# Hybrid transformer with retention, cross-attention, modulated attention, convolution and routed experts

A Trainium2 kernel in Tile, and a series of changes to it. Each change is traced through the code, then its result is given.

The kernel takes 1024 token rows, in eight tiles of 128 that the traces call rows 0 to 7, through retention, cross-attention, an MLP, a second attention and convolution mixer, and 16 routed experts. Most weights arrive by DMA in `raw` tiles, are split into a high and a low F32R part, and feed three matmuls per product (`mm3`) that accumulate in one-bank PSUM tiles. Python loops unroll everything, and every pool has one buffer per tag, so a later tile of a tag waits until the earlier one is released. Rows that pass between phases go through DRAM tiles such as `x3_d` and `hf_d`, and the experts gather rows of `hf_d` and all but the last scatter-add into `x3_d`. Tile derives waits from the order in which the code reads and writes these tiles.

## The inputs

The reference program's inputs, by name, type and shape:

~~~text
x: float32 [1, 1024, 1024]
mem: float32 [1, 256, 1024]
positions: int32 [1, 1024]
norm_mix_w: float32 [1024]
w_in: float32 [1024, 2560]
conv_w: float32 [31, 512]
conv_b: float32 [512]
conv_ln_w: float32 [512]
conv_ln_b: float32 [512]
ret_gn_w: float32 [512]
w_out: float32 [1024, 1024]
norm_xattn_w: float32 [1024]
norm_mem_w: float32 [1024]
xq_w: float32 [1024, 1024]
xkv_w: float32 [1024, 2048]
xo_w: float32 [1024, 1024]
norm_mlp_w: float32 [1024]
mlp_up_w: float32 [1024, 4096]
mlp_down_w: float32 [4096, 1024]
norm_f_w: float32 [1024]
c_2: float32 [1, 1024]
ctx_2: float32 [1, 256, 1024]
c_ctx_2: float32 [1024]
w_ada_2: float32 [1, 1024, 6144]
b_ada_2: float32 [1, 6144]
g_mix_2: float32 [1, 1024]
w_in_2: float32 [1, 1024, 2304]
conv_w_2: float32 [1, 3, 512]
sink_2: float32 [1, 8]
w_out_2: float32 [1, 1024, 1024]
g_ffn_2: float32 [1, 1024]
w_router_2: float32 [1, 1024, 16]
w_gate_2: float32 [1, 16, 1024, 1024]
w_up_2: float32 [1, 16, 1024, 1024]
w_down_2: float32 [1, 16, 1024, 1024]
g_final_2: float32 [1024]
~~~

## The kernel

This version passes the check below. Parts that the changes do not touch are left out, as marked.

~~~python
import math
from contextlib import ExitStack
import numpy as np
import concourse.bass as bass
import concourse.tile as tile
from concourse import mybir
from concourse._compat import with_exitstack
F32 = mybir.dt.float32
F32R = mybir.dt.float32r
BF = mybir.dt.bfloat16
I32 = mybir.dt.int32
U32 = mybir.dt.uint32
AF = mybir.ActivationFunctionType
OP = mybir.AluOpType
AX = mybir.AxisListType
EPS = 1e-6
MLP_CHUNKS = [2, 2] + [4] * 7
D = 1024
S = 1024
HALF = 512
NEG = -1.0e30
INV_FREQ = [1.0, 0.5623413324356079, 0.3162277638912201, 0.17782793939113617,
            0.10000000149011612, 0.05623413249850273, 0.03162277489900589,
            0.017782794311642647, 0.009999999776482582, 0.005623413249850273,
            0.003162277629598975, 0.0017782794311642647, 0.0010000000474974513,
            0.000562341301701963, 0.0003162277571391314, 0.00017782794020604342]
@with_exitstack
def tile_kernel(ctx: ExitStack, tc: tile.TileContext, d, out, stop=None, dbg=None):
    nc = tc.nc
    pe, act, dve, pool = nc.tensor, nc.scalar, nc.vector, nc.gpsimd
    cst = ctx.enter_context(tc.tile_pool(name="cst", bufs=1))
    ty = ctx.enter_context(tc.tile_pool(name="ty", bufs=1))
    sb = ctx.enter_context(tc.tile_pool(name="sb", bufs=1))
    psum = ExitStack()
    ps = [psum.enter_context(tc.tile_pool(name="psA", bufs=1, space=bass.MemoryType.PSUM))]
    def new_psum(name):
        psum.close()
        ps[0] = psum.enter_context(tc.tile_pool(name=name, bufs=1, space=bass.MemoryType.PSUM))
    ctx.callback(psum.close)
    dr = ctx.enter_context(tc.tile_pool(name="dr", bufs=1, space=bass.MemoryType.DRAM))
    cnt = [0]
    def nm(s):
        cnt[0] += 1
        return f"{s}_{cnt[0]}"
    def R(i, shape, dt=F32, name="r"):
        return sb.tile(shape, dt, tag=f"R{i}", bufs=1, name=nm(name))
    def T(i, shape, dt=F32, name="t"):
        return sb.tile(shape, dt, tag=f"T{i}", bufs=1, name=nm(name))
    def B(i, name="b"):
        return ps[0].tile([128, 512], F32, tag=f"B{i}", bufs=1, name=nm(name))
    class Ring:
        def __init__(self, items):
            self.items, self.n = list(items), 0
        def __call__(self):
            self.n += 1
            return self.items[(self.n - 1) % len(self.items)]
    tn = {}
    ty.tile([128, 72], F32, name="pad")
    def tiny(shape, role=None, ring=32):
        n = tn.get(role, 0)
        tn[role] = n + 1
        return ty.tile(shape, F32, tag=f"y{role or ''}{n % ring}", bufs=1, name=nm("y"))
    cst.tile([128, 16], F32, name="pad")
    ident = cst.tile([128, 128], F32, name="ident")
    with tc.high_priority(offset=3900):
        nc.sync.dma_start(ident, d["ident"])
    small = cst.tile([128, 216], F32, name="small")
    with tc.high_priority(offset=3890):
        nc.sync.dma_start(small, d["small"])
    kc = cst.tile([128, 40], F32, name="kc")
# ... lines 71 to 80 left out
    invf = kc[:, 22:38]
    def bcast(t, src, n):
        nc.sync.dma_start(t, bass.AP(tensor=src.tensor, offset=src.offset, ap=[[0, 128], [1, n]]))
        return t
    def bc(i, src, n=1024):
        return bcast(R(i, [128, n], name="bc"), src, n)
    def split(hi, lo, src):
        act.activation(hi, src, AF.Copy)
        dve.tensor_sub(lo, src, hi.bitcast(F32))
    raw_ring = [Ring([("raw", i) for i in range(3)])]
    w_ring = [Ring(range(5))]
    def raw_unit(src):
        pre, i = raw_ring[0]()
        raw = sb.tile([128, 1024], F32, tag=f"{pre}{i}", bufs=1, name=nm("raw"))
        nc.sync.dma_start(raw, src)
        return raw
    def wunits(src, i0, n, ahead=1500):
        res = []
        with tc.high_priority(offset=ahead):
            for u in range(i0, i0 + n):
                raw = raw_unit(src[u])
                w = sb.tile([128, 2, 1024], F32R, tag=f"W{w_ring[0]()}", bufs=1, name=nm("w"))
                split(w[:, 0, :], w[:, 1, :], raw)
                res.append(w)
        return res
    def mm3(out_, l, r, first, last):
        pe.matmul(out_, l[0], r[0], start=first, stop=False)
        pe.matmul(out_, l[0], r[1], start=False, stop=False)
        pe.matmul(out_, l[1], r[0], start=False, stop=last)
    def tm_part(p, lhs, units, k0, first, last):
        n = 2 * len(units)
        for k in range(n):
            w = units[k // 2]
            o = (k % 2) * 512
            mm3(p, lhs(k0 + k), (w[:, 0, o:o + 512], w[:, 1, o:o + 512]), first and k == 0, last and k == n - 1)
    def tm_block(p, lhs, units):
        tm_part(p, lhs, units, 0, True, True)
    def fm_block(p, unit, rhs, n=512):
        for k in range(8):
            mm3(p[:, :n], (unit[:, 0, k * 128:(k + 1) * 128], unit[:, 1, k * 128:(k + 1) * 128]),
                rhs(k), k == 0, k == 7)
    def rsqrt_of(ss, scale, n=1, eps=EPS):
        v = tiny([128, n])
        dve.tensor_scalar(v, ss, scale, eps, op0=OP.mult, op1=OP.add)
        s = tiny([128, n])
        act.activation(s, v, AF.Sqrt)
        r = tiny([128, n])
        dve.reciprocal(r, s)
        a = tiny([128, n])
        dve.tensor_mul(a, r, r)
        dve.tensor_mul(a, a, v)
        dve.tensor_scalar(a, a, -0.5, 1.5, op0=OP.mult, op1=OP.add)
        r2 = tiny([128, n])
        dve.tensor_mul(r2, r, a)
        return r2
    junk = cst.tile([128, 1024], BF, name="junk")
    def sumsq(x):
        ss = tiny([128, 1])
        act.activation(junk, x, AF.Square, accum_out=ss)
        return ss
    def row_rstd(x):
        return rsqrt_of(sumsq(x), 1.0 / D)
    def unit_rows(x):
        dve.tensor_scalar(x, x, row_rstd(x), None, op0=OP.mult)
        return x
    junk2 = T(6, [128, 1024], BF, name="junk2")
    def unit_tiles(xs):
# ... lines 148 to 161 left out
        return xs
    def scaled(dst, x, r, gain):
        dve.scalar_tensor_tensor(dst, x, r, gain, op0=OP.mult, op1=OP.mult)
        return dst
    tmod = Ring([4, 5, 7])
    def evac_split(hi, lo, p, gain=None, shift=None):
        if gain is None:
            act.activation(hi, p, AF.Copy)
# ... lines 170 to 173 left out
        else:
# ... lines 175 to 178 left out
            dve.tensor_sub(lo, f, hi.bitcast(F32))
    def col(c, k):
        return None if c is None else c[:, k:k + 1]
    def to_fm(xs, regs, banks, name="hT", gain=None, shift=None):
        res = []
        for k, reg in enumerate(regs):
            p = B(banks(), "ptT")
            for j, x in enumerate(xs):
                pe.transpose(p[:, j * 128:(j + 1) * 128], x[:, k * 128:(k + 1) * 128], ident)
            h = R(reg, [128, 2, 512], F32R, name=name)
            evac_split(h[:, 0, :], h[:, 1, :], p, col(gain, k), col(shift, k))
            res.append(h)
        return res
    def fm_pairs(xs, regs, banks, gain, shift=None):
        res = []
        for kp in range(4):
# ... lines 195 to 206 left out
        return res
    def pair_rhs(hP, sl):
        def f(k):
            h = hP[k // 2]
            return (h[:, k % 2, 0, sl], h[:, k % 2, 1, sl])
        return f
    def fm_one(x, regs, banks, parts=(0, 1), res=None, gain=None, shift=None):
        res = {} if res is None else res
        for kp in parts:
# ... lines 216 to 230 left out
        def f(k):
            h = res[k // 4]
            o = (k % 4) * 128
            return (h[:, 0, o:o + 128], h[:, 1, o:o + 128])
        return f, res
    def tile_of(hT, t):
        half, j = divmod(t, 4)
        def f(k):
            h = hT[half][k]
            return (h[:, 0, j * 128:(j + 1) * 128], h[:, 1, j * 128:(j + 1) * 128])
        return f
    def half_of(hT, half):
        def f(k):
            h = hT[half][k]
            return (h[:, 0, :], h[:, 1, :])
        return f
    def rows(t, n=1):
        return slice(t * 128, (t + n) * 128)
    def dbg_store(name, ap, src):
        if dbg is not None and name in dbg:
            nc.gpsimd.dma_start(dbg[name][ap], src)
    def load(t, src):
        nc.sync.dma_start(t, src)
        return t
    def store(dst, t):
        nc.sync.dma_start(dst, t)
    def dram(shape, name, dt=F32):
        return dr.tile(shape, dt, name=name)
    H = {0: list(range(0, 8)), 1: list(range(8, 16))}
# ... lines 260 to 274 left out
    pos_i = cst.tile([128, 8], I32, name="pos_i")
    load(pos_i, d["positions"])
    posf = cst.tile([128, 8], F32, name="posf")
# ... lines 278 to 282 left out
    TWO_PI = 2 * math.pi
# ... lines 284 to 286 left out
    MAGIC = 12582912.0
    def turns(k, a, unit):
        dve.tensor_scalar(k, a, 1.0 / (TWO_PI * unit), MAGIC, op0=OP.mult, op1=OP.add)
        dve.tensor_scalar(k, k, MAGIC, unit, op0=OP.subtract, op1=OP.mult)
    def less(a, k, c):
        dve.scalar_tensor_tensor(a, k, -c, a, op0=OP.mult, op1=OP.add)
# ... lines 293 to 339 left out
    for t in range(8):
# ... lines 341 to 345 left out
        A = T(4 + 2 * (t % 2), [128, 512], name="rotA")
# ... lines 347 to 351 left out
        A = A.rearrange("p (g h f) -> p g h f", g=16, h=2)
# ... lines 353 to 359 left out
    def v_tile(t):
        p = B(pv_ring(), "v")
        tm_block(p, tile_of(hT, t), uv)
        r2 = T(tr2(), [128, 512], name="vt")
        act.activation(r2, p, AF.Copy)
        store(v_d[t], r2)
    M = load(R(21, [128, 8, 128], name="M"), d["decay"].rearrange("p (h i) -> p h i", h=8))
# ... lines 367 to 370 left out
    def retention(t):
# ... lines 372 to 386 left out
        PT = []
# ... lines 388 to 453 left out
    def rg_tile(t):
        p = B(pv_ring(), "rg")
        tm_block(p, tile_of(hT, t), ug)
        r2 = T(tr2(), [128, 512], name="rg")
        act.activation(r2, p, AF.Silu)
        store(qr_d[t][:, 1, :], r2)
# ... lines 460 to 466 left out
    H = {0: [0, 1, 2, 3, 8, 9, 10, 11], 1: [4, 5, 6, 7, 12, 13, 14, 15]}
    ptl = Ring([6, 7])
    zr = Ring([0, 1, 2, 3])
    def merged_ret(half):
        yr = [R(17 + 2 * half + i, [128, 2, 512], name="yr") for i in range(2)]
        for j in range(4):
            load(yr[j // 2][:, j % 2, :], yr_d[half * 4 + j])
        return to_fm([yr[j // 2][:, j % 2, :] for j in range(4)], H[half][:4], ptl, name="mT", gain=g_ret)
# ... lines 475 to 525 left out
    hxT = Ring([4, 5, 6, 7])
    def add_out(src, units_src, act_T, tiles, dst_d, name, hxr):
        for nb in range(2):
            uni = wunits(units_src, 4 * nb, 4)
            cs = slice(nb * 512, (nb + 1) * 512)
            for t in tiles:
                x = load(hxr(), src[rows(t), cs])
                p = B(pm(), "wo")
                tm_block(p, tile_of(act_T, t), uni)
                dve.tensor_add(x, p, x)
                store(dst_d[rows(t), cs], x)
                dbg_store(name, (rows(t), cs), x)
    def hx_place():
        return T(hxT(), [128, 512], name="hx")
    def normed(src, half, g, regs, hregs, name):
        xs = []
        for j in range(4):
            x = load(R(regs[j], [128, 1024], name="hin"), src[rows(half * 4 + j), :])
            xs.append(unit_rows(x))
        return to_fm(xs, hregs, pt, name=name, gain=g)
    h1_d = dram([1024, 1024], "h1_d")
    h2_d = dram([1024, 1024], "h2_d")
    HIN = [17, 18, 19, 20]
# ... lines 549 to 553 left out
    def xattn(half):
        oT = []
        for h in range(4):
# ... lines 557 to 565 left out
            for jp in range(2):
# ... lines 567 to 578 left out
                P = T(Pring(), [128, 2, 256], name="P")
                sm = tiny([128, 2])
                for jj in range(2):
                    act.activation(P[:, jj, :], p3[:, jj, :], AF.Exp, bias=nmx[:, jj:jj + 1], scale=1.0 / 16,
                                   accum_out=sm[:, jj:jj + 1])
                rs = tiny([128, 2])
                dve.reciprocal(rs, sm)
                for jj in range(2):
                    dve.tensor_scalar(P[:, jj, :], P[:, jj, :], rs[:, jj:jj + 1], None, op0=OP.mult)
                    Ps.append(P[:, jj, :])
            PT = []
            for m in range(2):
                p = B(pt(), "PT")
                for j in range(4):
                    pe.transpose(p[:, rows(j)], Ps[j][:, rows(m)], ident)
                pr = R([21, 23][m], [128, 2, 512], F32R, name="PT")
                evac_split(pr[:, 0, :], pr[:, 1, :], p)
                PT.append(pr)
            for b in range(2):
                p = B(pm(), "o")
                nb, c0 = divmod(h * 256 + b * 128, 512)
                for m in range(2):
                    vt = Vt[m, nb]
                    mm3(p, (vt[:, 0, c0:c0 + 128], vt[:, 1, c0:c0 + 128]), (PT[m][:, 0, :], PT[m][:, 1, :]),
                        m == 0, m == 1)
                o = R(H[1][2 * h + b], [128, 2, 512], F32R, name="oT")
                evac_split(o[:, 0, :], o[:, 1, :], p)
                oT.append(o)
        return {half: oT}
    oT = xattn(0)
    hq[1] = normed(h1_d, 1, g_x, HIN, H[0], "hq")
    add_out(h1_d, d["xo_tm"], oT, range(4), h2_d, "h2", hx_place)
    oT = xattn(1)
    hm = {}
    hm[0] = normed(h2_d, 0, g_mlp, HIN, H[0], "hm")
    add_out(h1_d, d["xo_tm"], oT, range(4, 8), h2_d, "h2", hx_place)
    hm[1] = normed(h2_d, 1, g_mlp, HIN, H[1], "hm")
    acc = [load(R(24 + t, [128, 1024], name="acc"), h2_d[rows(t), :]) for t in range(8)]
    mod_d = dram([4, 1024], "mod_d")
    mws = T(8, [128, 512], name="mws")
# ... lines 619 to 621 left out
    for o in range(2):
        for h in range(2):
            c = bcast(T(4 + 2 * o + h, [128, 512], name="crow"), d["c_rows"][o, h * 512:(h + 1) * 512], 512)
            act.activation(c, c, AF.Silu)
            crow[o, h] = c
    def mod_blocks(b0, n):
        for b in range(b0, b0 + n):
            raw = load(R(32, [128, 1024], name="wada"), d["w_ada"][b])
            for o in range(2 if b < 16 else 1):
                for h in range(2):
                    dve.tensor_tensor_reduce(out=mjunk, in0=raw[:, h * 512:(h + 1) * 512], in1=crow[o, h],
                                             op0=OP.mult, op1=OP.add, scale=1.0, scalar=0.0,
                                             accum_out=mpart[:, h, 48 * o + b:48 * o + b + 1])
    rr = Ring([0, 1])
    rv = Ring([2, 3])
    UT = {0: [16, 21, 22, 23], 1: [17, 18, 19, 20]}
    ch0 = 0
    for ch, fbs in enumerate(MLP_CHUNKS):
        uT = {0: [], 1: []}
        for fb in range(fbs):
            uni = wunits(d["up_fm"], ch0 + fb, 1)
            for half in range(2):
                p = B(pm(), "up")
                fm_block(p, uni[0], half_of(hm, half))
                r = T(rr(), [128, 512], name="relu")
                act.activation(r, p, AF.Relu)
                v = T(rv(), [128, 512], name="sq")
                act.activation(v, r, AF.Square)
                ut = R(UT[half][fb], [128, 2, 512], F32R, name="uT")
                dve.tensor_copy(ut[:, 0, :], v)
                dve.tensor_sub(ut[:, 1, :], v, ut[:, 0, :].bitcast(F32))
                uT[half].append(ut)
        nu = fbs // 2
        if ch < 8:
            order = [(nb, t) for nb in range(2) for t in range(8)]
        else:
            order = [(nb, t) for t in range(8) for nb in range(2)]
        uni = {}
        for nb, t in order:
            if nb not in uni:
                uni[nb] = wunits(d["down_tm"], ch0 + nb * nu, nu)
            sl = slice(nb * 512, (nb + 1) * 512)
            p = B(pm(), "dn")
            tm_block(p, tile_of(uT, t), uni[nb])
            dve.tensor_add(acc[t][:, sl], p, acc[t][:, sl])
        ch0 += fbs
        if 1 <= ch < 7:
            mod_blocks(8 * ch - 8, 8)
    def row_bc(i, r):
        return bc(i, mod_d[r - 2:r - 1, :])
    def gain_of(i, src, r, tmp):
        a = row_bc(i, r)
        g = bc(tmp, src)
        dve.scalar_tensor_tensor(a, a, 1.0, g, op0=OP.add, op1=OP.mult)
        return a
    wf = bc(32, d["norm_f_w"])
    modT = cst.tile([128, 64], F32, name="modT")
    bcol = load(T(5, [128, 64], name="bcol"), d["b_col"])
    dve.tensor_add(modT, mpart[:, 0, :], mpart[:, 1, :])
    dve.tensor_add(modT, modT, bcol)
    a1, ca1, a2c = (cst.tile([128, 8], F32, name=n) for n in ("a1", "ca1", "a2c"))
    for a, o, g in ((a1, 8, g_mix), (ca1, 56, g_mix), (a2c, 32, g_ffn)):
        dve.scalar_tensor_tensor(a, modT[:, o:o + 8], 1.0, g, op0=OP.add, op1=OP.mult)
    sh1, csh, sh2c = modT[:, 0:8], modT[:, 48:56], modT[:, 24:32]
    p = B(pt(), "modT")
    pe.transpose(p[:32, 0:128], modT[:, 16:48], ident)
    mrow = T(6, [32, 128], name="mrow")
    act.activation(mrow, p[:32, 0:128], AF.Copy)
    store(mod_d.rearrange("r (k p) -> (r k) p", k=8), mrow)
    x2_d = dram([1024, 1024], "x2_d")
    hT2 = {}
    Z = [4, 5, 6, 7, 16, 17, 18, 19]
    zs = []
    for t in range(8):
        x = acc[t]
        dbg_store("h3", (rows(t), slice(0, 1024)), x)
        s1 = sumsq(x)
        dve.tensor_mul(x, x, wf)
        s2 = sumsq(x)
        r = rsqrt_of(s1, 1.0 / D)
        q2 = tiny([128, 1])
        dve.tensor_mul(q2, r, r)
        dve.tensor_mul(q2, q2, s2)
        r2 = rsqrt_of(q2, 1.0 / D)
        r3 = tiny([128, 1])
        dve.tensor_mul(r3, r, r2)
        z = R(Z[t], [128, 1024], name="z")
        dve.tensor_scalar(z, x, r3, None, op0=OP.mult)
        act.activation(x, x, AF.Copy, scale=r)
        store(x2_d[rows(t), :], x)
        zs.append(z)
    cx = [unit_rows(load(R(12 + j, [128, 1024], name="ctx"), d["ctx"][rows(j), :])) for j in range(2)]
    hT2[0] = to_fm(zs[:4], H[0], pt, name="hT2", gain=a1, shift=sh1)
    rope = load(T(8, [128, 2, 8, 32], name="rope"), d["rope"].rearrange("p (c t f) -> p c t f", c=2, t=8))
    def rotate(dst, p, nh, t):
        pv = p.rearrange("p (g f) -> p g f", f=32)
        A = T(2, [128, nh * 64], name="rA")
# ... lines 719 to 723 left out
        A = A.rearrange("p (h x f) -> p h x f", h=nh, x=2)
        Bt = Bt.rearrange("p (h x f) -> p h x f", h=nh, x=2)
        dv = dst.rearrange("p (h x f) -> p h x f", h=nh, x=2)
        dve.tensor_sub(dv[:, :, 0, :], A[:, :, 0, :], Bt[:, :, 1, :])
        dve.tensor_add(dv[:, :, 1, :], Bt[:, :, 0, :], A[:, :, 1, :])
    kvn = [0]
    def kv_tile(lhs, uni, t, kdst, vdst):
        kvn[0] += 1
        p = B(pm(), "kv")
# ... lines 733 to 759 left out
    q_d = [dram([128, 512], f"q_{t}") for t in range(8)]
    def kv_latent(t, uni):
        kv_tile(tile_of(hT2, t), uni, t, [K2[i][:, rows(t)] for i in range(4)], V2[1 + t // 4][:, t % 4, :])
    def q_tile(t, uni):
        p = B(pm(), "q2")
        tm_block(p, tile_of(hT2, t), uni)
        qr = T(t % 2, [128, 512], name="qr")
        rotate(qr, p, 8, t)
        store(q_d[t], qr)
# ... lines 769 to 781 left out
    sink8 = cst.tile([128, 8], F32, name="sink8")
    bcast(sink8, d["sink"], 8)
    nsink = cst.tile([128, 8], F32, name="nsink")
# ... lines 785 to 791 left out
    PO = Ring([5])
    PTB = Ring([6, 7])
    pT = Ring([(0, 1), (2, 3)])
    w_ring[0] = Ring(range(4))
    PW = sb.tile([128, 3, 640], F32, tag="W4", bufs=1, name="PW")
    def p_place(kv, i):
        if kv == 0:
            return R(28 + i, [128, 640], name="P2")
        return R(18, [128, 640], name="P2") if i == 3 else PW[:, i, :]
    def attention(t):
# ... lines 802 to 815 left out
        for kv in range(2):
            Pl = []
            for hp in range(2):
# ... lines 819 to 821 left out
                for jj in range(2):
                    h = h0 + jj
                    s2 = ps[0].tile([128, 1024], F32, tag=f"D{jj}", bufs=1, name=nm("s2"))
# ... lines 825 to 835 left out
                    P = p_place(kv, 2 * hp + jj)
# ... lines 837 to 844 left out
                for jj in range(2):
                    P = Pl[2 * hp + jj]
# ... lines 847 to 864 left out
            cor = T(4, [128, 512], name="cor")
            act.activation(cor[64:128, :], po[64:128, :], AF.Copy)
            att = T(5, [128, 512], name="att")
            dve.tensor_add(att[0:64, :], po[0:64, :], cor[64:128, :])
            ao = at_d[t // 4][kv * 256:(kv + 1) * 256, rows(t % 4)].rearrange("(h e) i -> e h i", h=4)
            store(ao, att[0:64, :].rearrange("p (h i) -> p h i", h=4))
    for t in range(8):
        attention(t)
    c_d = {}
    pmc = Ring([0])
    for c in range(4):
        uni = wunits(d["w_in2_fm"], 3 * c, 3)
        uc = R(16, [128, 1024], name="u2")
        yc = R(17, [128, 1024], name="y2")
        for half in range(2):
            sl = slice(half * HALF, (half + 1) * HALF)
            g = T(8, [128, 512], name="cg")
            p = B(pmc(), "cg")
            fm_block(p, uni[0], half_of(hT2, half))
            with tc.high_priority(offset=2000):
                act.activation(g, p, AF.Copy)
            p = B(pmc(), "hv")
            fm_block(p, uni[1], half_of(hT2, half))
            with tc.high_priority(offset=2000):
                dve.tensor_mul(uc[:, sl], p, g)
        with tc.high_priority(offset=2000):
            dve.tensor_scalar(yc, uc, convw2[:, c, 1:2], None, op0=OP.mult)
            dve.scalar_tensor_tensor(yc[:, 1:], uc[:, :1023], convw2[:, c, 0:1], yc[:, 1:], op0=OP.mult, op1=OP.add)
            dve.scalar_tensor_tensor(yc[:, :1023], uc[:, 1:], convw2[:, c, 2:3], yc[:, :1023], op0=OP.mult, op1=OP.add)
        c_d[c] = dram([128, 1024], f"c_{c}")
        for half in range(2):
            sl = slice(half * HALF, (half + 1) * HALF)
            p = B(pmc(), "bg")
            fm_block(p, uni[2], half_of(hT2, half))
            with tc.high_priority(offset=2000):
                dve.tensor_mul(yc[:, sl], p, yc[:, sl])
            store(c_d[c][:, sl], yc[:, sl])
    w_ring[0] = Ring(range(5))
    new_psum("psC")
    gt1 = row_bc(16, 2)
    a2 = gain_of(17, d["g_ffn"], 4, 32)
    sh2 = row_bc(32, 3)
    x3_d = dram([1024, 1024], "x3_d")
    hf_d = dram([1024, 1024], "hf_d")
    wr = T(8, [128, 8, 16], name="wr")
    aff = T(7, [128, 4, 48], name="aff")
    dve.memset(aff, 0.0)
    load(wr, d["w_router"].rearrange("p (k e) -> p k e", k=8))
    p = B(7, "lb")
    for k in range(8):
        pe.matmul(p[:, :16], sh2c[:, k:k + 1].to_broadcast([128, 128]), wr[:, k, :], start=(k == 0), stop=(k == 7))
    lbias = cst.tile([128, 16], F32, name="lbias")
    act.activation(lbias, p[:, :16], AF.Copy)
    dve.tensor_mul(wr, wr, a2c[:, :, None].to_broadcast([128, 8, 16]))
    pw = Ring([0, 1, 2, 3])
    pr_ = Ring([4, 5, 6])
    mfr = Ring([18, 19, 20, 21])
    gtr = Ring([0, 1, 2, 3])
    fTr = Ring([22, 23])
    late = []
    junk3 = T(6, [128, 1024], BF, name="junk3")
    def late_rows(t, x, r):
        act.activation(x, x, AF.Copy, scale=r)
        for b in range(2):
            p = B(pw(), "hT")
            for i in range(4):
                pe.transpose(p[:, rows(i)], x[:, rows(4 * b + i)], ident)
            f = R(fTr(), [128, 4, 128], name="hrT")
            for i in range(4):
                k = 4 * b + i
                act.activation(f[:, i, :], p[:, rows(i)], AF.Identity, scale=col(a2c, k), bias=col(sh2c, k))
            p = B(pw(), "hrow")
            for i in range(4):
                pe.transpose(p[:, rows(i)], f[:, i, :], ident)
            act.activation(x[:, b * 512:(b + 1) * 512], p, AF.Copy)
        store(hf_d[rows(t), :], x)
    def mixed(half):
        m2 = []
        for kp in range(4):
            f = R(mfr(), [128, 2, 512], name="mf")
            for i in range(2):
                k = 2 * kp + i
                load(f[:, i, :], at_d[half][rows(k), :] if k < 4 else c_d[k - 4][:, half * 512:(half + 1) * 512])
            for i in range(2):
                m = R(H[half][2 * kp + i], [128, 2, 512], F32R, name="m2")
                split(m[:, 0, :], m[:, 1, :], f[:, i, :])
                m2.append(m)
        m2 = {half: m2}
        hx = [load(R(24 + 4 * half + j, [128, 1024], name="x2"), x2_d[rows(half * 4 + j), :]) for j in range(4)]
        af = aff[:, :, 32 * half:32 * half + 16]
        for nb in range(2):
            uni = wunits(d["w_out2_tm"], 4 * nb, 4)
            for j in range(4):
                t = half * 4 + j
                x = hx[j]
                p = B(pw(), "wo2")
                tm_block(p, tile_of(m2, t), uni)
                sl = slice(nb * 512, (nb + 1) * 512)
                g = T(gtr(), [128, 512], name="gated")
                dve.tensor_mul(g, p, gt1[:, sl])
                dve.tensor_add(x[:, sl], g, x[:, sl])
                if nb == 0:
                    continue
                fT = R(fTr(), [128, 8, 128], name="x3T")
                for b in range(2):
                    p = B(pr_(), "x3T")
                    for i in range(4):
                        pe.transpose(p[:, rows(i)], x[:, rows(4 * b + i)], ident)
                    act.activation(fT[:, 4 * b:4 * b + 4, :].rearrange("p k i -> p (k i)"), p, AF.Copy)
                pl = B(pr_(), "lg")
                for k in range(8):
                    pe.matmul(pl[:, :16], fT[:, k, :], wr[:, k, :], start=(k == 0), stop=(k == 7))
                if t < 7:
                    r = row_rstd(x)
                else:
                    ss = tiny([128, 1])
                    dve.tensor_tensor_reduce(out=junk3, in0=x, in1=x, op0=OP.mult, op1=OP.add, scale=1.0,
                                             scalar=0.0, accum_out=ss)
                    r = rsqrt_of(ss, 1.0 / D)
                store(x3_d[rows(t), :], x)
                dbg_store("x3", (rows(t), slice(0, 1024)), x)
                dve.scalar_tensor_tensor(af[:, j, :], pl[:, :16], r, lbias, op0=OP.mult, op1=OP.add)
                if t >= 6:
                    late.append((t, x, r))
                    continue
                scaled(x, x, r, a2)
                dve.tensor_add(x, x, sh2)
                store(hf_d[rows(t), :], x)
        mx = tiny([128, 4])
        dve.tensor_reduce(mx, af, axis=AX.X, op=OP.max)
        dve.tensor_sub(af, af, mx[:, :, None].to_broadcast([128, 4, 16]))
        act.activation(af, af, AF.Exp)
        sm = tiny([128, 4])
        dve.tensor_reduce(sm, af, axis=AX.X, op=OP.add)
        dve.reciprocal(sm, sm)
        dve.tensor_mul(af, af, sm[:, :, None].to_broadcast([128, 4, 16]))
    mixed(0)
    mixed(1)
    p = B(7, "aT")
    for j in range(4):
        pe.transpose(p[:48, rows(j)], aff[:, j, :], ident)
    aT = T(4, [48, 512], name="aT")
    top = T(5, [48, 4, 128], name="top")
    G, Iu, If = top[:, 0, :], top[:, 1, :].bitcast(U32), top[:, 2, :]
    Gr = top[:, 3, :]
    dve.memset(top[:, 2:4, :], 0.0)
    src = p[:48, :]
    for r in range(16):
        sl = slice(8 * r, 8 * r + 8)
        dve.max(G[:, sl], src)
        dve.max_index(Iu[:, sl], G[:, sl], src)
        if r < 15:
            dve.match_replace(out=aT, in_to_replace=G[:, sl], in_values=src, imm_value=-1.0)
            src = aT
    for a in late:
        late_rows(*a)
    act.activation(Gr[0:16, :], G[0:16, :], AF.Copy)
    act.activation(Gr[32:48, :], G[32:48, ::-1], AF.Copy)
    dve.tensor_copy(If[0:16, :], Iu[0:16, :])
    dve.tensor_scalar(If[32:48, :], Iu[32:48, ::-1], 512.0, None, op0=OP.add)
    gi = T(0, [128, 6, 16], name="gi")
    p = B(4, "GT")
    pe.transpose(p[:, 0:48], Gr, ident[:48, :48])
    pe.transpose(p[:, 48:96], If, ident[:48, :48])
    dve.tensor_copy(gi.rearrange("p a e -> p (a e)"), p[:, 0:96])
    av, bv, ai, bi = (gi[:, i, :] for i in (0, 2, 3, 5))
    GT = cst.tile([128, 16], F32, name="GT")
    IT = cst.tile([128, 16], U32, name="IT")
    pick = T(2, [128, 2, 16], name="pick")
    dve.tensor_sub(pick[:, 1, :], ai, bi)
    dve.tensor_tensor(pick[:, 0, :], av, bv, op=OP.is_ge)
    dve.tensor_mul(pick[:, 1, :], pick[:, 1, :], pick[:, 0, :])
    it_ins = dve.tensor_add(IT, pick[:, 1, :], bi)
    dve.tensor_max(GT, av, bv)
    raw_ring[0] = Ring([("R", i) for i in H[0] + [24, 25, 26, 27, 18, 19, 20, 21]]
                       + [("raw", i) for i in range(3)] + [("R", i) for i in H[1] + [32]])
    PTB = Ring([6, 7])
    gt2 = row_bc(16, 5)
    pga = Ring([0, 1, 2, 3])
    sar = Ring([0, 1])
    xT = {}
    def gather(e):
        xs = R(28, [128, 1024], name="xs")
        nc.gpsimd.indirect_dma_start(out=xs, out_offset=None, in_=hf_d,
                                     in_offset=bass.IndirectOffsetOnAxis(ap=IT[:, e:e + 1], axis=0))
        xT[e] = fm_one(xs, [29, 30], PTB)[0]
    gather(0)
    for e in range(16):
        hh = R(31, [128, 1024], name="hh")
        hreg = [22, 23]
        hT_, hres = None, {}
        for nb in range(2):
            sl = slice(nb * 512, (nb + 1) * 512)
            if e + nb:
                ua = wunits(d["experts"], e * 24 + nb * 8, 4)
            else:
                with tc.issue_after(it_ins.ins):
                    ua = wunits(d["experts"], 0, 4)
            p = B(pga(), "ga")
            tm_block(p, xT[e], ua)
            sa = T(sar(), [128, 512], name="sa")
            act.activation(sa, p, AF.Silu)
            with tc.issue_after(it_ins.ins) if e + nb == 0 else ExitStack():
                uu = wunits(d["experts"], e * 24 + nb * 8 + 4, 4)
            p = B(pga(), "up")
            tm_block(p, xT[e], uu)
            dve.tensor_mul(hh[:, sl], p, sa)
            hT_, hres = fm_one(hh, hreg, PTB, parts=(nb,), res=hres)
        if e < 15:
            gather(e + 1)
        yy = R(17, [128, 1024], name="yy")
        pd = [B(4 + nb, "dn") for nb in range(2)]
        for kp in range(2):
            for nb in range(2):
                ud = wunits(d["experts"], e * 24 + 16 + kp * 4 + nb * 2, 2)
                tm_part(pd[nb], hT_, ud, 4 * kp, kp == 0, kp == 1)
        for nb in range(2):
            sl = slice(nb * 512, (nb + 1) * 512)
            dve.scalar_tensor_tensor(yy[:, sl], pd[nb], GT[:, e:e + 1], gt2[:, sl], op0=OP.mult, op1=OP.mult)
        if e < 15:
            nc.gpsimd.indirect_dma_start(out=x3_d, out_offset=bass.IndirectOffsetOnAxis(ap=IT[:, e:e + 1], axis=0),
                                         in_=yy, in_offset=None, compute_op=OP.add)
    gf = bc(28, d["g_final"])
    sq = tiny([128, 1])
    act.activation(sq, sa[:, 0:1], AF.Square)
    act.activation(sq, sq, AF.Sqrt)
    xl = R(29, [128, 1024], name="xl")
    nc.gpsimd.indirect_dma_start(out=xl, out_offset=None, in_=x3_d,
                                 in_offset=bass.IndirectOffsetOnAxis(ap=IT[:, 15:16], axis=0))
    xs = [raw_unit(x3_d[rows(t), :]) for t in range(8)]
    for t4 in (0, 4):
        ss = tiny([128, 4])
        for t in range(t4, t4 + 4):
            act.activation(junk, xs[t], AF.Square, accum_out=ss[:, t - t4:t - t4 + 1])
        r = rsqrt_of(ss, 1.0 / D, 4)
        for t in range(t4, t4 + 4):
            scaled(xs[t], xs[t], r[:, t - t4:t - t4 + 1], gf)
            store(out[rows(t), :], xs[t])
    with tc.high_priority(offset=1500):
        ss = tiny([128, 2])
        for nb in range(2):
            sl = slice(nb * 512, (nb + 1) * 512)
            dve.tensor_add(xl[:, sl], xl[:, sl], yy[:, sl])
            act.activation(junk[:, sl], xl[:, sl], AF.Square, accum_out=ss[:, nb:nb + 1])
        st = tiny([128, 1])
        dve.tensor_add(st, ss[:, 0:1], ss[:, 1:2])
        scaled(xl, xl, rsqrt_of(st, 1.0 / D), gf)
    nc.gpsimd.indirect_dma_start(out=out, out_offset=bass.IndirectOffsetOnAxis(ap=IT[:, 15:16], axis=0),
                                 in_=xl, in_offset=None)
def _tm(W, cols):
    K = W.shape[0]
    res = []
    for c0 in cols:
        b = W[:, c0:c0 + 512].reshape(K // 256, 2, 128, 512)
        res.append(np.transpose(b, (0, 2, 1, 3)).reshape(K // 256, 128, 1024))
    return np.ascontiguousarray(np.concatenate(res, 0))
def _fm(W, cols):
    res = []
    for c0 in cols:
        b = W[:, c0:c0 + 128].reshape(-1, 8, 128, 128)
        res.append(np.transpose(b, (0, 2, 1, 3)).reshape(-1, 128, 1024))
    return np.ascontiguousarray(np.concatenate(res, 0))
def _colp(v):
    return np.ascontiguousarray(v.reshape(-1, 128).T)
def _constants():
# ... lines 1130 to 1145 left out
    M = np.zeros((128, 8, 128), np.float64)
# ... lines 1147 to 1149 left out
    col = np.tile(np.arange(64), 16).astype(np.float32)
# ... lines 1151 to 1160 left out
def layout(inputs):
# ... lines 1162 to 1185 left out
    W = f["w_in"]
# ... lines 1187 to 1201 left out
    W = f["w_in_2"][0]
# ... lines 1203 to 1217 left out
def build(shapes, stop=None, dbg=None):
    import concourse.bacc as bacc
    nc = bacc.Bacc("TRN2", target_bir_lowering=False, num_devices=1)
    d = {n: nc.dram_tensor(n, s, dt, kind="ExternalInput").ap() for n, (s, dt) in shapes.items()}
    out = nc.dram_tensor("out_0_dram", (S, D), F32, kind="ExternalOutput").ap()
    dd = {n: nc.dram_tensor(n, s, F32, kind="ExternalOutput").ap() for n, s in (dbg or {}).items()}
    with tile.TileContext(nc) as tc:
        tile_kernel(tc, d, out, stop=stop, dbg=dd)
    return nc
def kernel(**inputs):
    from concourse.bass_utils import run_bass_kernel_spmd as _run
    arrays = layout(inputs)
    nc = build({n: (v.shape, mybir.dt.from_np(v.dtype)) for n, v in arrays.items()})
    r = _run(nc, [arrays], core_ids=[0])
    return r.results[0]["out_0_dram"].reshape(1, S, D)
~~~

## The check

Each version is built for the chip and then run in the instruction-level simulator with its race detector on. The run must end, and the outputs must be finite and agree with the reference within bounds. A version can fail by a data race (a PSUM bank conflict among them), a semaphore race, a deadlock, NaN or inf, wrong values, a read of memory that it has not written, or a refusal by the build. The simulator fills memory that was never written with NaN and refuses most reads of bytes that still belong to an earlier tile. Tile gives a tile its slot at its first write; tiles of one tag take their slots in the order in which the code first writes them, while other ready work may be reordered; a deadlock over slots is found when the kernel is built.

## Change 1, to the kernel above

~~~diff
--- before.py
+++ after.py
@@ -921,23 +921,10 @@
     mfr = Ring([18, 19, 20, 21])
     gtr = Ring([0, 1, 2, 3])
     fTr = Ring([22, 23])
-    late = []
+    last_row = []
     junk3 = T(6, [128, 1024], BF, name="junk3")
-    def late_rows(t, x, r):
-        act.activation(x, x, AF.Copy, scale=r)
-        for b in range(2):
-            p = B(pw(), "hT")
-            for i in range(4):
-                pe.transpose(p[:, rows(i)], x[:, rows(4 * b + i)], ident)
-            f = R(fTr(), [128, 4, 128], name="hrT")
-            for i in range(4):
-                k = 4 * b + i
-                act.activation(f[:, i, :], p[:, rows(i)], AF.Identity, scale=col(a2c, k), bias=col(sh2c, k))
-            p = B(pw(), "hrow")
-            for i in range(4):
-                pe.transpose(p[:, rows(i)], f[:, i, :], ident)
-            act.activation(x[:, b * 512:(b + 1) * 512], p, AF.Copy)
-        store(hf_d[rows(t), :], x)
+    def scaled_ins(dst, x, r, gain):
+        return dve.scalar_tensor_tensor(dst, x, r, gain, op0=OP.mult, op1=OP.mult)
     def mixed(half):
         m2 = []
         for kp in range(4):
@@ -983,13 +970,15 @@
                     r = rsqrt_of(ss, 1.0 / D)
                 store(x3_d[rows(t), :], x)
                 dbg_store("x3", (rows(t), slice(0, 1024)), x)
-                dve.scalar_tensor_tensor(af[:, j, :], pl[:, :16], r, lbias, op0=OP.mult, op1=OP.add)
-                if t >= 6:
-                    late.append((t, x, r))
+                hrow = x if t < 7 else R(18, [128, 1024], name="hrow")
+                i1 = scaled_ins(hrow, x, r, a2)
+                i2 = dve.scalar_tensor_tensor(af[:, j, :], pl[:, :16], r, lbias, op0=OP.mult, op1=OP.add)
+                if t == 7:
+                    tc.keep_in_program_order(i2)
+                    last_row.append(hrow)
                     continue
-                scaled(x, x, r, a2)
-                dve.tensor_add(x, x, sh2)
-                store(hf_d[rows(t), :], x)
+                dve.tensor_add(hrow, hrow, sh2)
+                store(hf_d[rows(t), :], hrow)
         mx = tiny([128, 4])
         dve.tensor_reduce(mx, af, axis=AX.X, op=OP.max)
         dve.tensor_sub(af, af, mx[:, :, None].to_broadcast([128, 4, 16]))
@@ -1003,31 +992,32 @@
     p = B(7, "aT")
     for j in range(4):
         pe.transpose(p[:48, rows(j)], aff[:, j, :], ident)
+    hrow = last_row[0]
+    i1 = dve.tensor_add(hrow, hrow, sh2)
+    store(hf_d[rows(7), :], hrow)
     aT = T(4, [48, 512], name="aT")
     top = T(5, [48, 4, 128], name="top")
     G, Iu, If = top[:, 0, :], top[:, 1, :].bitcast(U32), top[:, 2, :]
-    Gr = top[:, 3, :]
-    dve.memset(top[:, 2:4, :], 0.0)
     src = p[:48, :]
     for r in range(16):
         sl = slice(8 * r, 8 * r + 8)
-        dve.max(G[:, sl], src)
+        i1 = dve.max(G[:, sl], src)
+        if r == 0:
+            tc.keep_in_program_order(i1)
         dve.max_index(Iu[:, sl], G[:, sl], src)
         if r < 15:
             dve.match_replace(out=aT, in_to_replace=G[:, sl], in_values=src, imm_value=-1.0)
             src = aT
-    for a in late:
-        late_rows(*a)
-    act.activation(Gr[0:16, :], G[0:16, :], AF.Copy)
-    act.activation(Gr[32:48, :], G[32:48, ::-1], AF.Copy)
+    Gr = top[32:48, 3, :]
+    act.activation(Gr, G[32:48, ::-1], AF.Copy)
     dve.tensor_copy(If[0:16, :], Iu[0:16, :])
     dve.tensor_scalar(If[32:48, :], Iu[32:48, ::-1], 512.0, None, op0=OP.add)
-    gi = T(0, [128, 6, 16], name="gi")
+    gi = T(0, [128, 4, 16], name="gi")
     p = B(4, "GT")
-    pe.transpose(p[:, 0:48], Gr, ident[:48, :48])
-    pe.transpose(p[:, 48:96], If, ident[:48, :48])
-    dve.tensor_copy(gi.rearrange("p a e -> p (a e)"), p[:, 0:96])
-    av, bv, ai, bi = (gi[:, i, :] for i in (0, 2, 3, 5))
+    for i, (v, b) in enumerate(((G, 0), (If, 0), (top[:, 3, :], 32), (If, 32))):
+        pe.transpose(p[:, 16 * i:16 * i + 16], v[b:b + 16, :], ident[b:b + 16, b:b + 16])
+    dve.tensor_copy(gi.rearrange("p a e -> p (a e)"), p[:, 0:64])
+    av, ai, bv, bi = (gi[:, i, :] for i in range(4))
     GT = cst.tile([128, 16], F32, name="GT")
     IT = cst.tile([128, 16], U32, name="IT")
     pick = T(2, [128, 2, 16], name="pick")
@@ -1064,8 +1054,7 @@
             tm_block(p, xT[e], ua)
             sa = T(sar(), [128, 512], name="sa")
             act.activation(sa, p, AF.Silu)
-            with tc.issue_after(it_ins.ins) if e + nb == 0 else ExitStack():
-                uu = wunits(d["experts"], e * 24 + nb * 8 + 4, 4)
+            uu = wunits(d["experts"], e * 24 + nb * 8 + 4, 4)
             p = B(pga(), "up")
             tm_block(p, xT[e], uu)
             dve.tensor_mul(hh[:, sl], p, sa)
~~~

The change sends row tile 7 through `hrow` in R18 instead of `late_rows`, drops the memset of `top`, transposes four 16-partition slices, and frees `uu` from `issue_after`. Two things are to be checked: whether every partition of `top` that the four transposes read has been written, and whether `hrow` takes R18 only after its `mf` tile is finished and reaches `hf_d` before `gather(0)` reads it.

`dve.max(G[:, sl], src)` works on `src`, first `p[:48, :]` and then the 48-partition `aT`, so 16 rounds fill partitions 0-47 of `G`. `If[0:16, :]` and `If[32:48, :]` are written by DVE, and `act.activation(Gr, G[32:48, ::-1], AF.Copy)` writes partitions 32-47 of `top[:, 3, :]`. The transposes read just these slices, so every partition they read is written.

`mfr` gives R18 to `kp` 0 of each half. The splits that read it feed `m2`, which row 7 needs, so `hrow` follows them. `store(hf_d[rows(7), :], hrow)` precedes `gather(0)`, and Tile tracks `hf_d`. This place holds.

`p = B(4, "GT")` is one bank. With `b` = 0, 0, 32, 32, the second and third transposes use row tiles 0 and 32, and each writes 16 fp32 columns of all 128 partitions. One awaits DVE's `If`, the other ScalarE's `Gr`; only queue order separates them. The Trainium skill, "PSUM — Partial Sum Buffer", says different row tiles cannot access one bank at once and software must synchronise them. The two writes race.

Verdict: it fails with a data race.

Result: the version failed with a data race.

~~~text
PsumBankConflict: PSUM bank conflict (core 0): PE WRITE(GT_2804_15677) and the earlier PE WRITE(GT_2804_15677) both use PSUM bank 5, partitions 0-31, and nothing orders them: the earlier instruction is PE instruction #8731 and engine PE is only synchronized with PE instructions through #8729. PSUM collision: two Tensor Engine matmuls from different row tiles (stationary operands at SBUF partitions 0 and 32, tiling mode 32x128) write the same PSUM bank quadrant (partitions 0-127 and 0-127) without ordering. The PE array runs different row tiles of one tiling mode concurrently; on trn2 this is NRT error 1004 (PSUM_COLLISION) at 4 or more fp32 columns per matmul and silently wrong sums at 1-2 columns. Order the two with a semaphore wait, or put them on different banks. (neuron-cc's scheduler fences such pairs, in a pass concourse does not run; Tile serializes the accesses to each PSUM bank.)
[cut]
~~~

## Change 2, to the kernel above

~~~diff
--- before.py
+++ after.py
@@ -15,6 +15,7 @@
 AX = mybir.AxisListType
 EPS = 1e-6
 MLP_CHUNKS = [2, 2] + [4] * 7
+MOD_BLOCKS = [8, 8] + [5] * 6 + [2]
 D = 1024
 S = 1024
 HALF = 512
@@ -635,8 +636,7 @@
     rr = Ring([0, 1])
     rv = Ring([2, 3])
     UT = {0: [16, 21, 22, 23], 1: [17, 18, 19, 20]}
-    ch0 = 0
-    for ch, fbs in enumerate(MLP_CHUNKS):
+    def mlp_chunk(ch, ch0, fbs, last):
         uT = {0: [], 1: []}
         for fb in range(fbs):
             uni = wunits(d["up_fm"], ch0 + fb, 1)
@@ -652,7 +652,7 @@
                 dve.tensor_sub(ut[:, 1, :], v, ut[:, 0, :].bitcast(F32))
                 uT[half].append(ut)
         nu = fbs // 2
-        if ch < 8:
+        if not last:
             order = [(nb, t) for nb in range(2) for t in range(8)]
         else:
             order = [(nb, t) for t in range(8) for nb in range(2)]
@@ -664,9 +664,110 @@
             p = B(pm(), "dn")
             tm_block(p, tile_of(uT, t), uni[nb])
             dve.tensor_add(acc[t][:, sl], p, acc[t][:, sl])
+    pu = Ring([4, 5, 6, 7])
+    def x_place(i, name):
+        if i < 4:
+            return [R(16 + 2 * i + f, [128, 2, 512], F32R, name=name) for f in range(2)]
+        w = sb.tile([128, 2, 2, 512], F32R, tag=f"W{i - 1}", bufs=1, name=nm(name))
+        return [w[:, 0], w[:, 1]]
+    def mlp_chunk_7(ch0):
+        def u_block(unit, half, place):
+            p = B(pu(), "up")
+            fm_block(p, unit, half_of(hm, half))
+            v = T(place, [128, 512], name="sq")
+            act.activation(v, p, AF.Relu)
+            act.activation(v, v, AF.Square)
+            return v
+        def put(op, v):
+            split(op[:, 0, :], op[:, 1, :], v)
+        def w_place():
+            return sb.tile([128, 2, 1024], F32R, tag=f"W{w_ring[0]()}", bufs=1, name=nm("w"))
+        def product(bank, op, w, first, last):
+            for j in range(4):
+                for f in range(2):
+                    o = f * 512
+                    mm3(bank[j], (op[f][:, 0, rows(j)], op[f][:, 1, rows(j)]),
+                        (w[:, 0, o:o + 512], w[:, 1, o:o + 512]), first and f == 0, last and f == 1)
+        def add(bank, half, nb):
+            sl = slice(nb * 512, (nb + 1) * 512)
+            for j in range(4):
+                a = acc[4 * half + j]
+                dve.tensor_add(a[:, sl], bank[j], a[:, sl])
+        xA, xB = x_place(0, "x11"), x_place(1, "s3")
+        s3, x21 = [], []
+        for f in range(2):
+            uni = wunits(d["up_fm"], ch0 + f, 1)
+            a = u_block(uni[0], 0, 2 * f)
+            put(xA[f], a)
+            b = u_block(uni[0], 1, 2 * f + 1)
+            dve.tensor_sub(a, a, b)
+            put(xB[f], a)
+            s3.append(a)
+            x21.append(b)
+        w = wunits(d["down_tm"], ch0, 1)[0]
+        bA = [B(j, "dnA") for j in range(4)]
+        product(bA, xA, w, True, True)
+        add(bA, 0, 0)
+        xC, xD, xE, xF, xG = (x_place(i, n) for i, n in ((2, "x22"), (3, "s1"), (4, "s2"), (5, "x12"), (0, "s4")))
+        for f in range(2):
+            uni = wunits(d["up_fm"], ch0 + 2 + f, 1)
+            b = u_block(uni[0], 1, 6)
+            put(xC[f], b)
+            dve.tensor_add(x21[f], x21[f], b)
+            put(xD[f], x21[f])
+            dve.tensor_sub(s3[f], b, s3[f])
+            put(xE[f], s3[f])
+            a = u_block(uni[0], 0, 7)
+            put(xF[f], a)
+            dve.tensor_sub(a, a, s3[f])
+            put(xG[f], a)
+        def wsplit(src):
+            w = w_place()
+            split(w[:, 0, :], w[:, 1, :], src)
+            return w
+        with tc.high_priority(offset=1500):
+            y11, y12, y22 = (raw_unit(d["down_tm"][ch0 + i]) for i in (0, 2, 3))
+            dve.tensor_sub(y11, y12, y11)
+            t1 = wsplit(y11)
+            dve.tensor_sub(y11, y22, y11)
+            t2 = wsplit(y11)
+            dve.tensor_sub(y12, y22, y12)
+            t3 = wsplit(y12)
+        bB = [B(4 + j, "dnB") for j in range(4)]
+        product(bB, xD, t1, True, True)
+        add(bB, 1, 1)
+        product(bA, xE, t2, False, True)
+        add(bA, 0, 1)
+        with tc.high_priority(offset=1500):
+            y21 = raw_unit(d["down_tm"][ch0 + 1])
+            dve.tensor_sub(y11, y21, y11)
+            t4 = wsplit(y11)
+            w22 = wsplit(y22)
+            w21 = wsplit(y21)
+        product(bA, xB, t3, False, True)
+        add(bA, 1, 1)
+        product(bA, xC, t4, False, True)
+        add(bA, 1, 0)
+        product(bB, xG, w22, False, True)
+        add(bB, 0, 1)
+        bC = [B(j, "dnC") for j in range(4)]
+        product(bC, xF, w21, True, True)
+        add(bC, 0, 0)
+    ch0 = 0
+    mb = 0
+    for ch, fbs in enumerate(MLP_CHUNKS):
+        if ch == 2:
+            w_ring[0] = Ring(range(3))
+        if ch == len(MLP_CHUNKS) - 1:
+            w_ring[0] = Ring(range(5))
+        if 2 <= ch < len(MLP_CHUNKS) - 1:
+            mlp_chunk_7(ch0)
+        else:
+            mlp_chunk(ch, ch0, fbs, ch == len(MLP_CHUNKS) - 1)
         ch0 += fbs
-        if 1 <= ch < 7:
-            mod_blocks(8 * ch - 8, 8)
+        n = MOD_BLOCKS[ch]
+        mod_blocks(mb, n)
+        mb += n
     def row_bc(i, r):
         return bc(i, mod_d[r - 2:r - 1, :])
     def gain_of(i, src, r, tmp):
~~~

The change computes MLP chunks 2 to 7 with seven block products instead of eight, through `mlp_chunk_7`, and redistributes the `mod_blocks` calls. Two things are to be checked: whether the `raw` slot that `y21` takes can be released before any instruction that needs `y21`, and whether `bA` and `bB` hold the intended partial sums at each `add` as later products accumulate onto them.

`raw_ring` holds three slots, each tag with `bufs=1`, and `raw_unit` deals them in turn. The generator over `(0, 2, 3)` draws `y11`, `y12` and `y22`. Then `wsplit`, `product` and `add` draw none, since `w_place` takes W tags only. The next draw is `y21`, three after `y11`, so it needs the slot of `y11`.

`y11` is released after its last accessors: `dve.tensor_sub(y11, y21, y11)` and the `wsplit(y11)` that makes `t4`. The load of `y21` waits for that release, the release waits for the subtraction, and the subtraction waits for the load. The circle closes in the first call, at `ch` 2, and no other slot of that tag exists.

`bA` holds x11·y11, then adds s2·t2, s3·t3 and x22·t4 with `first` False; `bB` holds s1·t1, then adds s4·y22. Each `add` follows the product that completes the sum it reads, and t4 = y21 − t2 has the right sign. By the algebra the sums are the intended ones, but the build stops on the slots before any product runs.

Verdict: it deadlocks.

Result: the version deadlocked.

~~~text
DeadlockException: Deadlock detected!
Tile ctx_1770_10943 (needed by I-10944, InstDMACopy from kernel.py::254) is waiting for a slot of tag 'R12' of pool 'sb' (bufs=1); all of that tag's slots are held by hm_1074_6057.
Tile ctx_1777_10960 (needed by I-10961, InstDMACopy from kernel.py::254) is waiting for a slot of tag 'R13' of pool 'sb' (bufs=1); all of that tag's slots are held by hm_1076_6065.
Tile raw_1242_7169 (needed by I-7170, InstDMACopy from kernel.py::96) is waiting for a slot of tag 'raw2' of pool 'sb' (bufs=1); all of that tag's slots are held by raw_1232_7091.
Tile raw_1285_7498 (needed by I-7499, InstDMACopy from kernel.py::96) is waiting for a slot of tag 'raw0' of pool 'sb' (bufs=1); all of that tag's slots are held by raw_1259_7321.
[cut]
~~~

## Change 3, to the kernel above

~~~diff
--- before.py
+++ after.py
@@ -974,19 +974,10 @@
                 pl = B(pr_(), "lg")
                 for k in range(8):
                     pe.matmul(pl[:, :16], fT[:, k, :], wr[:, k, :], start=(k == 0), stop=(k == 7))
-                if t < 7:
-                    r = row_rstd(x)
-                else:
-                    ss = tiny([128, 1])
-                    dve.tensor_tensor_reduce(out=junk3, in0=x, in1=x, op0=OP.mult, op1=OP.add, scale=1.0,
-                                             scalar=0.0, accum_out=ss)
-                    r = rsqrt_of(ss, 1.0 / D)
+                r = row_rstd(x)
+                dve.scalar_tensor_tensor(af[:, j, :], pl[:, :16], r, lbias, op0=OP.mult, op1=OP.add)
                 store(x3_d[rows(t), :], x)
                 dbg_store("x3", (rows(t), slice(0, 1024)), x)
-                dve.scalar_tensor_tensor(af[:, j, :], pl[:, :16], r, lbias, op0=OP.mult, op1=OP.add)
-                if t >= 6:
-                    late.append((t, x, r))
-                    continue
                 scaled(x, x, r, a2)
                 dve.tensor_add(x, x, sh2)
                 store(hf_d[rows(t), :], x)
~~~

The change handles rows 6 and 7 in `mixed` like the other rows, with `row_rstd`, `scaled` and an immediate `hf_d` store, and computes the logits before the `x3_d` store. Two things are to be checked: whether the in-place scaling of `x` waits for the `x3_d` store that reads it, and whether `a2` and `sh2` keep R17 and R32 until rows 6 and 7 have used them.

For each `t`, `store(x3_d[rows(t), :], x)` now stands after the logits and before `scaled(x, x, r, a2)`. The store is a DMA that reads `x`; the scaling is a DVE write of the same tile. Tile records that read, so the write carries a wait on the DMA's completion. The logits line writes only `af` and reads `pl`, `r` and `lbias`, so moving it leaves `x` untouched. `x3_d` receives the unscaled row.

`a2` sits in R17 and `sh2` in R32. Their last readers are now `scaled` and `dve.tensor_add(x, x, sh2)` at `t` = 7. The next tile of R17 is `yy`, and R32 returns as the 28th and last entry of the new `raw_ring`. Both are first written after `mixed(1)` in the code, and each waits for the release that follows those readers. Rows 6 and 7 need neither later tile, so no circle forms.

`late` stays empty, so its loop does nothing. All eight rows of `hf_d` are stored before `gather(0)`, each as x·r·a2 + sh2.

Verdict: it passes the check.

Result: the version passed the check.

## Change 4, to the kernel above

~~~diff
--- before.py
+++ after.py
@@ -921,23 +921,10 @@
     mfr = Ring([18, 19, 20, 21])
     gtr = Ring([0, 1, 2, 3])
     fTr = Ring([22, 23])
-    late = []
+    last_row = []
     junk3 = T(6, [128, 1024], BF, name="junk3")
-    def late_rows(t, x, r):
-        act.activation(x, x, AF.Copy, scale=r)
-        for b in range(2):
-            p = B(pw(), "hT")
-            for i in range(4):
-                pe.transpose(p[:, rows(i)], x[:, rows(4 * b + i)], ident)
-            f = R(fTr(), [128, 4, 128], name="hrT")
-            for i in range(4):
-                k = 4 * b + i
-                act.activation(f[:, i, :], p[:, rows(i)], AF.Identity, scale=col(a2c, k), bias=col(sh2c, k))
-            p = B(pw(), "hrow")
-            for i in range(4):
-                pe.transpose(p[:, rows(i)], f[:, i, :], ident)
-            act.activation(x[:, b * 512:(b + 1) * 512], p, AF.Copy)
-        store(hf_d[rows(t), :], x)
+    def scaled_ins(dst, x, r, gain):
+        return dve.scalar_tensor_tensor(dst, x, r, gain, op0=OP.mult, op1=OP.mult)
     def mixed(half):
         m2 = []
         for kp in range(4):
@@ -983,13 +970,15 @@
                     r = rsqrt_of(ss, 1.0 / D)
                 store(x3_d[rows(t), :], x)
                 dbg_store("x3", (rows(t), slice(0, 1024)), x)
-                dve.scalar_tensor_tensor(af[:, j, :], pl[:, :16], r, lbias, op0=OP.mult, op1=OP.add)
-                if t >= 6:
-                    late.append((t, x, r))
+                hrow = x if t < 7 else R(18, [128, 1024], name="hrow")
+                i1 = scaled_ins(hrow, x, r, a2)
+                i2 = dve.scalar_tensor_tensor(af[:, j, :], pl[:, :16], r, lbias, op0=OP.mult, op1=OP.add)
+                if t == 7:
+                    tc.keep_in_program_order(i2)
+                    last_row.append(hrow)
                     continue
-                scaled(x, x, r, a2)
-                dve.tensor_add(x, x, sh2)
-                store(hf_d[rows(t), :], x)
+                dve.tensor_add(hrow, hrow, sh2)
+                store(hf_d[rows(t), :], hrow)
         mx = tiny([128, 4])
         dve.tensor_reduce(mx, af, axis=AX.X, op=OP.max)
         dve.tensor_sub(af, af, mx[:, :, None].to_broadcast([128, 4, 16]))
@@ -1003,6 +992,9 @@
     p = B(7, "aT")
     for j in range(4):
         pe.transpose(p[:48, rows(j)], aff[:, j, :], ident)
+    hrow = last_row[0]
+    i1 = dve.tensor_add(hrow, hrow, sh2)
+    store(hf_d[rows(7), :], hrow)
     aT = T(4, [48, 512], name="aT")
     top = T(5, [48, 4, 128], name="top")
     G, Iu, If = top[:, 0, :], top[:, 1, :].bitcast(U32), top[:, 2, :]
@@ -1011,23 +1003,23 @@
     src = p[:48, :]
     for r in range(16):
         sl = slice(8 * r, 8 * r + 8)
-        dve.max(G[:, sl], src)
+        i1 = dve.max(G[:, sl], src)
+        if r == 0:
+            tc.keep_in_program_order(i1)
         dve.max_index(Iu[:, sl], G[:, sl], src)
         if r < 15:
             dve.match_replace(out=aT, in_to_replace=G[:, sl], in_values=src, imm_value=-1.0)
             src = aT
-    for a in late:
-        late_rows(*a)
-    act.activation(Gr[0:16, :], G[0:16, :], AF.Copy)
-    act.activation(Gr[32:48, :], G[32:48, ::-1], AF.Copy)
+    Gr = top[32:48, 3, :]
+    act.activation(Gr, G[32:48, ::-1], AF.Copy)
     dve.tensor_copy(If[0:16, :], Iu[0:16, :])
     dve.tensor_scalar(If[32:48, :], Iu[32:48, ::-1], 512.0, None, op0=OP.add)
-    gi = T(0, [128, 6, 16], name="gi")
+    gi = T(0, [128, 4, 16], name="gi")
     p = B(4, "GT")
-    pe.transpose(p[:, 0:48], Gr, ident[:48, :48])
-    pe.transpose(p[:, 48:96], If, ident[:48, :48])
-    dve.tensor_copy(gi.rearrange("p a e -> p (a e)"), p[:, 0:96])
-    av, bv, ai, bi = (gi[:, i, :] for i in (0, 2, 3, 5))
+    for i, (v, b) in enumerate(((G, 0), (If, 0), (top[:, 3, :], 32), (If, 32))):
+        pe.transpose(p[:, 16 * i:16 * i + 16], v[b:b + 16, :], ident[b:b + 16, b:b + 16])
+    dve.tensor_copy(gi.rearrange("p a e -> p (a e)"), p[:, 0:64])
+    av, ai, bv, bi = (gi[:, i, :] for i in range(4))
     GT = cst.tile([128, 16], F32, name="GT")
     IT = cst.tile([128, 16], U32, name="IT")
     pick = T(2, [128, 2, 16], name="pick")
@@ -1064,8 +1056,7 @@
             tm_block(p, xT[e], ua)
             sa = T(sar(), [128, 512], name="sa")
             act.activation(sa, p, AF.Silu)
-            with tc.issue_after(it_ins.ins) if e + nb == 0 else ExitStack():
-                uu = wunits(d["experts"], e * 24 + nb * 8 + 4, 4)
+            uu = wunits(d["experts"], e * 24 + nb * 8 + 4, 4)
             p = B(pga(), "up")
             tm_block(p, xT[e], uu)
             dve.tensor_mul(hh[:, sl], p, sa)
~~~

The change replaces `late_rows` by scaling row 7 into `hrow` in R18, keeps the memset of `top`, transposes four 16-partition slices into `gi`, and frees `uu` from `issue_after`. Two things are to be checked: whether `hrow` takes R18 only after its `mf` tile is finished and reaches `hf_d` before `gather(0)`, and whether the four transposes fill `gi` in the order that `av, ai, bv, bi` unpack.

`mfr` deals R18 to `kp` 0 of both halves. In half 1 the two `split` calls read that `mf` tile into `m2`, and row 7's `tm_block` needs those `m2` tiles, so the first write of `hrow` comes after R18 is released. `store(hf_d[rows(7), :], hrow)` is coded before `gather(0)`, which reads the tracked tile `hf_d`. This place holds.

The loop puts `G` at 0, `If` at 0, `top[:, 3, :]` at 32 and `If` at 32 into columns 0, 16, 32 and 48. The copy of `p[:, 0:64]` makes these `gi[:, 0, :]` to `gi[:, 3, :]`, which matches `av, ai, bv, bi`.

All four transposes write `p = B(4, "GT")`, one bank, on 128 partitions and 16 fp32 columns each. The second takes its operands from partition 0, the third from partition 32: two different row tiles. Their waits are for DVE's `If[0:16, :]` and ScalarE's `Gr`, none for each other. By the Trainium skill, "PSUM — Partial Sum Buffer", such writes to one bank need synchronisation by software, so they race.

Verdict: it fails with a data race.

Result: the version failed with a data race.

~~~text
PsumBankConflict: PSUM bank conflict (core 0): PE WRITE(GT_2804_15678) and the earlier PE WRITE(GT_2804_15678) both use PSUM bank 5, partitions 0-31, and nothing orders them: the earlier instruction is PE instruction #8731 and engine PE is only synchronized with PE instructions through #8729. PSUM collision: two Tensor Engine matmuls from different row tiles (stationary operands at SBUF partitions 0 and 32, tiling mode 32x128) write the same PSUM bank quadrant (partitions 0-127 and 0-127) without ordering. The PE array runs different row tiles of one tiling mode concurrently; on trn2 this is NRT error 1004 (PSUM_COLLISION) at 4 or more fp32 columns per matmul and silently wrong sums at 1-2 columns. Order the two with a semaphore wait, or put them on different banks. (neuron-cc's scheduler fences such pairs, in a pass concourse does not run; Tile serializes the accesses to each PSUM bank.)
[cut]
~~~
